# A change to a kernel

A Trainium2 kernel in raw Bass. Each change is traced through the code before it is run; then its result is given, and at the end why.

## The inputs

From the reference program:

~~~python
D_MODEL = 1024
BATCH = 1
SEQ = 256
DEPTH = 2
GRID_W = 64
CTX_LEN = 256
D_FF = 2816
CONV_WIDTH = 31
CONV_PAD = (CONV_WIDTH - 1) // 2
N_Q_HEADS = 16
N_KV_HEADS = 4
HEAD_DIM = 64
WINDOW = 128
BLOCK = 128
ROPE_BASE = 10000.0
NORM_EPS = 1e-6
N_MOD = 9
N_CONV_LAYERS = (DEPTH + 1) // 2
N_ATTN_LAYERS = DEPTH // 2
Q_DIM = N_Q_HEADS * HEAD_DIM
KV_DIM = N_KV_HEADS * HEAD_DIM
N_HEADS = D_MODEL // HEAD_DIM
MOBA_HEADS = N_HEADS // 2
DIL_HEADS = N_HEADS - MOBA_HEADS
MOBA_BLOCK = 256
MOBA_TOPK = 3
MOBA_QCHUNK = 16
DIL_PAIRS = ((128, 1), (512, 4), (2048, 16))
DIL_BLOCK = 128
NSA_HEADS = N_HEADS
NSA_GROUPS = 4
NSA_HPG = NSA_HEADS // NSA_GROUPS
NSA_CMP_LEN = 32
NSA_CMP_STRIDE = 16
NSA_CMP_HIDDEN = 2 * HEAD_DIM
NSA_SEL_BLOCK = 64
NSA_SEL_TOPN = 16
NSA_WINDOW = 512
NSA_WIN_BLOCK = 128
NSA_QCHUNK = 32
NSA_FORCE = 1.0e6
REL_BUCKETS = 32
REL_MAX_DIST = 2048
FFN_HIDDEN = -((-8 * D_MODEL) // (3 * 256)) * 256
PLE_DIM = 256
N_EVEN = (DEPTH + 1) // 2
def setup_inputs(seed=0):
    out = dict(first_inputs(seed))
    for name, value in second_inputs(seed + 1).items():
        if name != "x":
            out[name + "_2"] = value
    return out
def setup_inputs(seed=0):
    import zlib
    import numpy as np
    out = dict(_drawn_inputs(seed))
    spreads = {}
    factors = {'conv_pw1_b': 8.0,
     'conv_dw_b': 5.316,
     'conv_ln_b': 7.179,
     'conv_pw2_b': 4.038,
     'attn_sink': 8.0,
     'norm_mix_2': 8.0,
     'norm_ffn_2': 5.176,
     'norm_ple_2': 200.0,
     'qn_moba_2': 8.0,
     'kn_moba_2': 8.0,
     'qn_dil_2': 8.0,
     'kn_dil_2': 8.0,
     'qn_nsa_2': 8.0,
     'kn_cmp_2': 100.314,
     'kn_slc_2': 8.0,
     'kn_win_2': 8.0,
     'cmp_k_pos_2': 8.0,
     'cmp_k_b1_2': 64.0,
     'cmp_k_b2_2': 187.564,
     'cmp_v_pos_2': 24.371,
     'cmp_v_b1_2': 200.0,
     'cmp_v_b2_2': 64.0}
    for name, (base, spread) in spreads.items():
        noise = np.random.default_rng([zlib.crc32(name.encode()), seed]).standard_normal(out[name].shape)
        drawn = base * np.exp(spread * noise) if base else spread * noise
        out[name] = jnp.asarray(drawn.astype(out[name].dtype))
    for name, factor in factors.items():
        out[name] = (out[name] * factor).astype(out[name].dtype)
    return out
~~~

## The kernel

This version passes the check below. Parts that the changes do not touch are left out, as marked.

~~~python
from contextlib import ExitStack
import numpy as np
import concourse.bass as bass
from concourse import mybir
F32 = mybir.dt.float32
F32R = mybir.dt.float32r
ALU = mybir.AluOpType
ACT = mybir.ActivationFunctionType
AX = mybir.AxisListType
P = 128
D = 1024
DT = D // P
S = 256
HID = 2816
HT = HID // P
NH, HD, NKV = 16, 64, 4
SLAB_K, SLAB_N = 8, 256
SLAB = SLAB_K * SLAB_N
FIRST, SECOND = slice(0, SLAB // 2), slice(SLAB // 2, SLAB)
CONV_W = 31
PAD = (CONV_W - 1) // 2
DVE_EARLY, DVE_LATE, PE_TILES = (0, 1), (2,), (3, 4, 5, 6, 7)
EARLY, CHAIN = 2 * (CONV_W - 1), 3 * (CONV_W - 1)
GROUP = 32
SHIFTS = P // GROUP
# ... lines 26 to 31 left out
ROOT_EPS = float(np.float32(EPS ** 0.5))
MASKED = -1.0e30
UNITS = 2 * NH
CK, CV, K0, K1, Q0, Q1, Q2, Q3, GT, V0, V1 = range(11)
# ... lines 36 to 64 left out
    scale = HD ** -0.5
# ... lines 66 to 90 left out
VCOL = {}
# ... lines 92 to 95 left out
NVEC = _at
# ... lines 97 to 99 left out
    def __init__(self, kind, slabs=0, T=S, mod=None, layer=0, ada=0, gate=None, how=None, gain=None, what=None):
        self.kind, self.slabs, self.T, self.mod, self.layer = kind, slabs, T, mod, layer
        self.ada, self.gate, self.how, self.gain, self.what = ada, gate, how, gain, what
        self.late, self.feeds, self.norm, self.both, self.direct = False, None, None, False, False
# ... lines 104 to 112 left out
    for st in plan:
        if st.kind == "norm":
            home = 0 if st.T == 2 * S and plan[plan.index(st) + 1].kind != "qkv" else 48
        st.home = home
        st.g_home = 80 if st.T == 2 * S else 0
def make_plan():
    st = [Stage("start"), Stage("ada", ada=10)]
    both = 2 * S
# ... lines 121 to 155 left out
    for i, norm in enumerate(st):
# ... lines 157 to 160 left out
    for i, norm in enumerate(st):
# ... lines 162 to 173 left out
    at = dict(up=0, rs=0, inv=0, direct=0, add=0, n=0, m=0, u=0, h=0, sq=0, sum=0, std=0, g=0, q=0, att=0, qk=0, gp=0, ple=0)
    plan = make_plan()
    made, before = 0, None
    for st in plan:
        st.made = made
        st.add0, st.up0, st.rs0 = at["add"], at["up"], at["rs"]
        st.n0, st.m0, st.g0, st.q0, st.qk0, st.att0 = at["n"], at["m"], at["g"], at["q"], at["qk"], at["att"]
        st.gp0, st.ple0, st.inv0, st.direct0 = at["gp"], at["ple"], at["inv"], at["direct"]
        st.u0, st.h0, st.sq0, st.sum0, st.std0 = at["u"], at["h"], at["sq"], at["sum"], at["std"]
# ... lines 183 to 210 left out
        elif st.kind in ("qknorm", "nsa"):
# ... lines 212 to 215 left out
        if st.kind in ("down", "pw2", "wo", "ada"):
# ... lines 217 to 219 left out
        if st.kind in ("norm", "conv"):
# ... lines 221 to 225 left out
        if st.kind not in ("mods", "pleload", "pleproj"):
# ... lines 227 to 235 left out
def freed(m):
    return 2 + m // 2
# ... lines 238 to 240 left out
    def done(self, ins):
        ins.then_inc(self.sem, 1)
        self.n += 1
        self.eng.wait_ge(self.sem, self.n + self.dyn)
# ... lines 245 to 248 left out
    def loop(self, i, per):
        self.dyn = i * per
    def end(self, per, times):
        self.dyn = 0
        self.n += per * (times - 1)
def across(ap, n, at=1):
# ... lines 255 to 257 left out
def build(nc, slabs_d, x_d, vec_d, const_d, w2_d, tab_d, hot_d, rope_d, mask_d, p_d, out_d, stop_after=None):
    plan, NS = plan_with_counts()
    if stop_after is not None:
        end = plan[stop_after]
        end.kind = "end"
# ... lines 263 to 268 left out
    with ExitStack() as ctx:
        def sb(name, shape, dt=F32, where=ctx):
            return where.enter_context(nc.sbuf_tensor(name, shape, dt))
        def sem(name):
            return ctx.enter_context(nc.semaphore(name))
# ... lines 274 to 276 left out
        whi = sb("whi", [P, 2, SLAB], F32R)
        wlo = sb("wlo", [P, 2, SLAB], F32R)
        const = sb("const", [P, NKEPT])
        vec = sb("vec", [P, NVEC])
        w2 = sb("w2", [P, 256])
        gate_sb = sb("gate_sb", [P, 2, 512])
        prod = sb("prod", [P, 2, 512])
# ... lines 284 to 288 left out
        eps = sb("eps", [P, 1])
# ... lines 290 to 316 left out
            QK = sb("QK", [P, 16, S], F32, at)
# ... lines 318 to 345 left out
        headones = const[:, P:2 * P]
# ... lines 347 to 350 left out
        sq = gate_sb
# ... lines 352 to 354 left out
        acc = ctx.enter_context(nc.psum_tensor("acc", [P, 2, 2, 512], F32))
        Mod = ctx.enter_context(nc.psum_tensor("Mod", [P, 512], F32))
        B = [Mod] + [ctx.enter_context(nc.psum_tensor(f"bank{i}", [P, 512], F32)) for i in (5, 6, 7)]
# ... lines 358 to 364 left out
        hi_ready = sem("hi_ready")
        lo_half = sem("lo_half")
        lo_ready = sem("lo_ready")
        half_used = sem("half_used")
        slab_used = sem("slab_used")
        acc_free = [sem("acc_free0"), sem("acc_free1")]
# ... lines 371 to 391 left out
        sum_done = sem("sum_done")
        std_ready = sem("std_ready")
# ... lines 394 to 409 left out
        w4_landed = sem("w4_landed")
        w4_ready = sem("w4_ready")
# ... lines 412 to 417 left out
        qk_done = sem("qk_done")
# ... lines 419 to 452 left out
        def operand(st):
            return two_views(split_x, st.home, X_TILES)
# ... lines 455 to 470 left out
        def raw_of(n, cols):
            return raw[:, n % 2, cols]
# ... lines 473 to 576 left out
        def _(pool):
            nc.gpsimd.memset(eps[:, :], EPS).then_inc(eps_ready, 1)
# ... lines 579 to 583 left out
            pool.sem_inc(qk_done, 2)
# ... lines 585 to 601 left out
            def shifted_taps():
                pool.dma_start(groups[:, :], const_d[:, NCONST - GROUP:NCONST]).then_inc(w4_landed, 16)
                for k in range(SHIFTS):
                    src = bass.AP(vec_d.tensor, VCOL["dw_w"] + CONV_W * PE_TILES[0] + k,
                                  [[NVEC, GROUP], [NVEC * GROUP, SHIFTS], [1, CONV_W * len(PE_TILES)]])
                    pool.dma_start(w4[GROUP * k:GROUP * k + GROUP].rearrange("p a b c -> p a (b c)"), src)\
                        .then_inc(w4_landed, 16)
                pool.wait_ge(w4_landed, 16 * SHIFTS + 16)
                for k in range(CONV_W % SHIFTS, SHIFTS):
                    last = SHIFTS * (QUADS - 1)
                    nc.gpsimd.memset(w4[GROUP * k:GROUP * k + GROUP, :, :, last], 0.0).then_inc(w4_ready, 1)
            def shifted_tiles(st, i):
                mine = [j for j in (2 * i, 2 * i + 1) if j in PE_TILES]
                if mine:
                    pool.wait_ge(acc_free[(st.m0 + 1) % 2], freed(st.m0 + 1) + i)
                for j in mine:
                    e = j - PE_TILES[0]
                    pool.dma_start(u_d[e], ubuf[:, j, :, :].rearrange("p s t -> p (s t)")).then_inc(u_stored[e], 16)
                for j in mine:
                    e = j - PE_TILES[0]
                    pool.wait_ge(u_stored[e], 16)
                    if e >= RING:
                        pool.wait_ge(tile_done, e - RING + 1)
                    for k in range(SHIFTS):
                        src = bass.AP(u_d.tensor, e * P * 2 * SP_ + k,
# ... lines 627 to 632 stand in the diff
                for k in range(1, st.items, 2):
                    if k >= 4:
                        pool.wait_ge(h_ready, st.h0 + k - 3)
                    nc.gpsimd.tensor_tensor(ub[:, k % 4, :], x[:, k, 0:S], rs[:, 0:S], ALU.mult).then_inc(u_pool, 1)
            go, skewed = 0, False
# ... lines 638 to 643 stand in the diff
                    pool.dma_start(skew_d, bass.AP(lines_d.tensor, 0, [[0, P], [1, NH * 768]])).then_inc(skew_done, 16)
                if st.kind == "pw1":
                    pool.wait_ge(slab_used, st.n0 + 1)
                    shifted_taps()
                    for i in range(4):
                        shifted_tiles(st, i)
# ... lines 650 to 654 left out
                if st.kind in ("qknorm", "nsa"):
                    go += 1
                    pool.wait_ge(pool_go, go)
                    ab = st.kind == "qknorm"
                    if not ab:
                        for kv in range(2):
                            pool.dma_start(mlp[:, kv, :], slabs_d[st.n0 + st.q0 + MLP_ROW + kv])\
                                .then_inc(mlp_landed[kv], 16)
# ... lines 663 to 668 stand in the diff
                        nc.gpsimd.memset(sc[:, :, :], 0.0).then_inc(vm_zero, 1)
                if st.kind == "nsa":
                    pool.wait_ge(vm_zero, 3)
                    pool.wait_ge(cmp_dve, 3)
                    for hl in range(4):
                        pool.dma_start(Vm[32 * hl:32 * hl + NCMP, hl:NH:4, :], vcmp[0:NCMP, :, :])\
                            .then_inc(vm_landed, 16)
                if st.kind == "pleload":
                    if st.layer:
                        pool.wait_ge(p_split, 2 * st.layer)
                    pool.dma_start(ptok[:, :, :], p_d[st.layer]).then_inc(p_landed, 16)
        @block.scalar
        def _(act):
            step = Steps(act, act_step)
            act.dma_start(vec[:, :], vec_d).then_inc(vec_landed, 16)
            act.dma_start(const[:, :], const_d[:, 0:NKEPT]).then_inc(const_landed, 16)
            act.dma_start(w2[:, :], w2_d).then_inc(const_landed, 16)
            def hi(n, i=0, per=0, halves=(0, 1)):
                if n >= NS:
                    return
                act.wait_ge(slab_landed[n % 2], landed(n) + i * (8 * per))
                for half in halves:
                    cols, used, ready = ((FIRST, half_used, hi_half), (SECOND, slab_used, hi_ready))[half]
                    if n >= 2:
                        act.wait_ge(used, n - 1 + i * per)
                    nc.scalar.activation(whi[:, n % 2, cols], raw_of(n, cols), ACT.Copy).then_inc(ready, 1)
# ... lines 695 to 698 left out
            def start(st):
                act.wait_ge(vec_landed, 16)
                act.wait_ge(eps_ready, 4)
                nc.scalar.activation(cwin[:, :, 2], vec[:, VCOL["c"]:VCOL["c"] + DT], ACT.Silu).then_inc(c_ready, 1)
# ... lines 703 to 711 left out
            def squares(st, first, last):
                for c in range(first, last):
                    if c >= 2:
                        act.wait_ge(sum_done, st.sum0 + c - 1)
                    nc.scalar.activation(sq[:, c % 2, 0:st.T], x[:, c, 0:st.T], ACT.Square).then_inc(sq_ready, 1)
            def root(st):
                act.wait_ge(sum_done, st.sum0 + (1 if st.summed else DT))
                if st.late:
                    nc.scalar.activation(rs[:, 0:st.T], sums[:, 0:st.T], ACT.Sqrt, bias=eps[:, 0:1],
                                         scale=1.0 / D).then_inc(std_ready, 1)
                    return
                if st.both:
                    nc.scalar.activation(rs_tok[:, 2:4], tok_sums[:, 2:4, 0], ACT.Sqrt, bias=eps[:, 0:1],
                                         scale=1.0 / (D * ROOT_EPS * ROOT_EPS))
                n = st.T // P
                nc.scalar.activation(rs_tok[:, 0:n], tok_sums[:, 0:n, 0], ACT.Sqrt,
                                     bias=(eps_sq if st.both else eps)[:, 0:1], scale=1.0 / D).then_inc(std_ready, 1)
# ... lines 729 to 777 left out
            def residual(st):
                ks = st.slabs // 4
                hhi, hlo = operand(st.feeds or st)
                def last_squares(m):
                    preload(ACT.Sqrt)
                    act.wait_ge(sq_added, st.add0 + 4)
                    for t in range(2):
# ... lines 785 to 788 left out
                        ins = nc.scalar.activation(sq[:, t, 0:st.T], x[:, 6 + t, 0:st.T], ACT.Square,
                                                   scale=ROOT_EPS if st.both else 1.0)
                        if st.both:
                            g = VCOL["final_g"] + 6 + t
                            ins = nc.scalar.activation(sq[:, t, S:2 * S], x[:, 6 + t, 0:S], ACT.Square,
                                                       scale=vec[:, g:g + 1])
                        ins.then_inc(sq_half if t == 0 else sq_ready, 1)
                def half(i):
                    for c in range(2):
                        for kk in range(ks):
# ... lines 799 to 803 left out
                            if kk == ks - 1:
                                m = st.m0 + c
                                act.wait_ge(acc_free[m % 2], freed(m) + i)
                                if st.feeds:
                                    for t in range(2):
                                        g = st.feeds.gain + 2 * c + t
                                        nc.scalar.activation(hhi[:, bass.ds(2 * c + t + 4 * i, 1), 0:S],
                                                             x[:, bass.ds(2 * c + t + 4 * i, 1), 0:S], ACT.Copy,
                                                             scale=vec[:, bass.ds(g + 4 * i, 1)]).then_inc(h_hi, 1)
# ... lines 813 to 820 left out
                            hi(st.n0 + 2 + ks * c + kk, i, 2 * ks,
                               halves=(1,) if kk == ks - 1 and st.direct else (0, 1))
# ... lines 823 to 826 left out
            def norm(st):
# ... lines 828 to 846 left out
                for k in range(st.items):
# ... lines 848 to 855 left out
                    if st.how == "mod":
                        ins = nc.scalar.activation(dst, ub[:, k % 4, :], ACT.Identity,
                                                   bias=mB[:, st.mod, c, s:s + 1])
# ... lines 859 to 873 left out
            def pw1(st):
                for i in range(4):
# ... lines 876 to 882 left out
                    for t in range(2):
                        at = VCOL["pw1_b"] + DT + t + 2 * i
                        ins = nc.scalar.activation(gate_sb[:, t, :], acc[:, st.m0 % 2, t, :], ACT.Sigmoid,
                                                   bias=vec[:, at:at + 1])
# ... lines 887 to 889 left out
            def conv(st):
# ... lines 891 to 898 left out
                def ln_root(s):
                    cols = slice(S * s, S * s + S)
                    act.wait_ge(sum_done, st.sum0 + s + 1)
                    nc.scalar.activation(rs[:, cols], B[1 + 2 * s][:, cols], ACT.Sqrt, bias=eps[:, 0:1], scale=1.0 / D)\
                        .then_inc(std_ready, 1)
                for s in range(2):
                    for c in range(DT):
# ... lines 906 to 909 left out
                        nc.scalar.activation(ln_sq[:, c, cols], v[:, c, cols], ACT.Square).then_inc(sq_ready, 1)
                ln_root(1)
                preload(ACT.Silu)
                for c in range(DT):
# ... lines 914 to 916 left out
                    step.done(nc.scalar.activation(sq[:, c % 2, :], v[:, c, :], ACT.Silu,
                                                   bias=vec[:, VCOL["ln_b"] + c:VCOL["ln_b"] + c + 1]))
                    nc.scalar.activation(hhi[:, c, :], sq[:, c % 2, :], ACT.Copy).then_inc(h_hi, 1)
            def qkv(st):
                for c in range(6):
                    n, m = st.n0 + c, st.m0 + c
                    act.wait_ge(slab_used, n + 1)
# ... lines 924 to 926 left out
                    elif c == 4:
                        ins = nc.scalar.activation(kraw[:, :, :], a, ACT.Copy)
                    else:
                        ins = nc.scalar.activation(vt[:, 0:1024], a.rearrange("p a b -> p (a b)"), ACT.Copy)
                    ins.then_inc(acc_free[m % 2], 1)
                    if c < 5:
                        hi(n + 2)
                    if c == 4:
                        copy_k(plan[plan.index(st) + 1])
# ... lines 936 to 953 stand in the diff
                def raw_rows(p):
                    act.wait_ge(slab_used, n + p + 1)
                    for half in range(2):
                        for src in range(2):
                            ins = nc.scalar.activation(
                                craw[64 * half:64 * half + 64, p, 2 * src:2 * src + 2, 0:S - 16 * half],
                                acc[64 * src:64 * src + 64, (m + p) % 2, :, 16 * half:S], ACT.Copy)
                    ins.then_inc(acc_free[(m + p) % 2], 1)
                def heads(p):
                    c, j = NSA_HEADS.index(p) % 2, NSA_ROWS[p]
                    act.wait_ge(slab_used, n + p + 1)
# ... lines 965 to 967 left out
                def head_root(p):
                    h = NSA_HEADS.index(p)
                    act.wait_ge(sum_done, st.sum0 + h + 1)
                    act.wait_ge(qk_done, st.qk0 + h + 1)
                    nc.scalar.activation(prod[:, h % 2, :], B[1 + h % 2][:, :], ACT.Sqrt, bias=eps[:, 0:1],
                                         scale=1.0 / HD).then_inc(std_ready, 1)
# ... lines 974 to 978 left out
                def value_rows(p):
                    act.wait_ge(slab_used, n + p + 1)
                    nc.scalar.activation(
                        vt[:, 0:1024].rearrange("p (a b) -> p a b", a=2)[:, :, 256 * (p - V0):256 * (p - V0 + 1)],
                        acc[:, (m + p) % 2, :, 0:S], ACT.Copy).then_inc(acc_free[(m + p) % 2], 1)
# ... lines 984 to 998 left out
                step.done(nc.scalar.activation(kf, B[0][:, 64:128], ACT.Identity,
                                               bias=vec[:, VCOL["cmp_k_b2"]:VCOL["cmp_k_b2"] + 1]))
# ... lines 1001 to 1044 left out
            def att(st):
                A0 = 32 * st.att0
                def exps(u):
# ... lines 1048 to 1050 left out
                    for s in range(2 if st.what == "nsa" else 1):
                        ins = nc.scalar.activation(probs(st, u)[:, keys * s:keys * (s + 1)],
                                                   probs(st, u)[:, keys * s:keys * (s + 1)], ACT.Exp,
                                                   bias=sp[:, 2 + s:3 + s], accum_out=sp[:, 4 + s:5 + s])
# ... lines 1055 to 1074 left out
                ab = st.what == "ab"
# ... lines 1076 to 1140 left out
        def _(dve):
            step = Steps(dve, dve_step)
            def lo(n, i=0, per=0, halves=(0, 1)):
                if n >= NS:
                    return
                for half in halves:
                    cols, ready, low = ((FIRST, hi_half, lo_half), (SECOND, hi_ready, lo_ready))[half]
                    dve.wait_ge(ready, n + 1 + i * per)
                    nc.vector.tensor_tensor(wlo[:, n % 2, cols], raw_of(n, cols),
                                            whi[:, n % 2, cols].bitcast(F32), ALU.subtract).then_inc(low, 1)
# ... lines 1151 to 1201 left out
            def norm(st):
# ... lines 1203 to 1215 left out
                def low(k):
# ... lines 1217 to 1219 left out
                    if st.how == "mod":
                        ins = nc.vector.scalar_tensor_tensor(hlo[:, c, cols], ub[:, k % 4, :],
                                                             mB[:, st.mod, c, s:s + 1],
                                                             hhi[:, c, cols].bitcast(F32), ALU.add, ALU.subtract)
                    elif k % 2:
                        ins = nc.vector.scalar_tensor_tensor(hlo[:, c, cols], ub[:, k % 4, :], gain_of(st, c),
                                                             hhi[:, c, cols].bitcast(F32), ALU.mult, ALU.subtract)
                    else:
                        ins = nc.vector.tensor_tensor(hlo[:, c, cols], ub[:, k % 4, :],
                                                      hhi[:, c, cols].bitcast(F32), ALU.subtract)
                    ins.then_inc(h_ready, 1)
                for k in (0, 2) if st.shared else (0, 1, 2):
# ... lines 1232 to 1238 stand in the diff
                    if k + 3 < st.items and (k % 2 or not st.shared):
                        if k:
                            dve.wait_ge(h_ready, st.h0 + k)
# ... lines 1242 to 1247 stand in the diff
                scale = across(rs[:, 0:S], 2)
                ghi, glo = gated_operand(st)
                dve.wait_ge(rs_ready, st.rs0)
                with dve.Fori(0, 11) as i:
                    lo(n + 2, i, 2, (0,))
                    dve.wait_ge(slab_used, n + 1 + 2 * i)
                    nc.vector.tensor_tensor(gate_sb[:, :, 0:S], a, scale, ALU.mult).then_inc(acc_free[m % 2], 1)
                    lo(n + 2, i, 2, (1,))
                    lo(n + 3, i, 2, (0,))
                    dve.wait_ge(slab_used, n + 2 + 2 * i)
                    nc.vector.tensor_tensor(prod[:, :, S:2 * S], b, scale, ALU.mult).then_inc(acc_free[(m + 1) % 2], 1)
                    dve.wait_ge(acc_free[(m + 1) % 2], freed(m + 1) + i)
# ... lines 1260 to 1265 left out
                    tiles = bass.ds(2 * i, 2)
                    nc.vector.tensor_tensor(glo[:, tiles, 0:S], prod[:, :, 0:S], ghi[:, tiles, 0:S].bitcast(F32),
                                            ALU.subtract).then_inc(g_lo, 1)
            def up(st):
# ... lines 1270 to 1274 left out
                for first, count, ada in ((0, both, True), (both, 11 - both, False)):
# ... lines 1276 to 1279 left out
                    T = st.T
                    with dve.Fori(0, count) as i:
                        lo(n + 2, i, 2)
                        lo(n + 3, i, 2, (0,))
                        dve.wait_ge(acc_free[m % 2], freed(m) + i)
# ... lines 1285 to 1290 left out
                        tiles = bass.ds(2 * first + 2 * i, 2)
                        nc.vector.tensor_tensor(glo[:, tiles, 0:T], prod[:, :, 0:T],
                                                ghi[:, tiles, 0:T].bitcast(F32), ALU.subtract).then_inc(g_lo, 1)
            def residual(st):
# ... lines 1295 to 1309 left out
                def half(i):
                    for c in range(2):
                        m = st.m0 + c
                        for kk in range(ks):
                            n = st.n0 + ks * c + kk
                            last = st.direct and (i, c, kk) == (1, 1, ks - 1)
                            if kk == ks - 1:
# ... lines 1317 to 1319 left out
                                if st.mod is None:
                                    tiles = bass.ds(2 * c + 4 * i, 2)
# ... lines 1322 to 1352 left out
            def chain(first, last):
                for i in range(first, last):
                    late = i >= EARLY
                    tiles = DVE_LATE if late else DVE_EARLY
# ... lines 1357 to 1406 left out
            def conv(st):
# ... lines 1408 to 1419 left out
                for s in range(2):
                    cols = slice(S * s, S * s + S)
                    for c in range(DT):
                        nc.vector.scalar_tensor_tensor(v[:, c, cols], B[2][:, cols], -1.0 / D, v[:, c, cols],
                                                       ALU.mult, ALU.add).then_inc(d_ready, 1)
                for s in range(2):
                    cols = slice(S * s, S * s + S)
                    dve.wait_ge(std_ready, st.std0 + s + 1)
# ... lines 1428 to 1430 left out
                def scaled(c):
                    g = VCOL["ln_g"] + c
                    nc.vector.scalar_tensor_tensor(v[:, c, :], v[:, c, :], vec[:, g:g + 1], rs[:, :],
                                                   ALU.mult, ALU.mult).then_inc(u_ready, 1)
# ... lines 1435 to 1442 left out
            def qkv(st):
                let_pool_load()
                for c in range(6):
# ... lines 1446 to 1453 left out
                    tmp = prod[:, 0, :].rearrange("p (a b) -> p a b", a=2)
                    dve.wait_ge(rot_done, j + 1)
                    nc.vector.tensor_tensor(tmp, B[1 + j % 2][:, :].rearrange("p (a b) -> p a b", a=2),
                                            across(sin, 2), ALU.mult).then_inc(rope_done, 1)
                    step.done(nc.vector.tensor_tensor(t, t, across(cos, 2), ALU.mult))
                    dve.wait_ge(rope_done, j + 1)
                    step.done(nc.vector.tensor_tensor(t, t, tmp, ALU.add))
# ... lines 1461 to 1482 stand in the diff
                dve.wait_ge(std_ready, st.std0 + c + 7)
                step.done(nc.vector.reciprocal(prod[:, c, cols], prod[:, c, cols]))
                g = st.gain + 6 + c
                step.done(nc.vector.scalar_tensor_tensor(QK[:, 12 + i, :], QK[:, 12 + i, :], vec[:, g:g + 1],
                                                         prod[:, c, cols], ALU.mult, ALU.mult))
                if i % 2:
                    nc.vector.memset(junk[:, :], 0.0).then_inc(qk_done, 1)
            def nsa(st):
                n, m = st.n0, st.m0
                let_pool_load()
                def blocks(kv):
                    dve.wait_ge(acc_free[(m + kv) % 2], freed(m + kv))
# ... lines 1495 to 1501 left out
                def head_norm(p):
                    h, j = NSA_HEADS.index(p), NSA_ROWS[p]
                    dve.wait_ge(std_ready, st.std0 + h + 1)
                    step.done(nc.vector.reciprocal(prod[:, h % 2, :], prod[:, h % 2, :]))
                    tiles = QK[:, 2 * j:2 * j + 2, :]
                    nc.vector.scalar_tensor_tensor(
                        tiles, tiles, vec[:, st.gain + j:st.gain + j + 1],
                        prod[:, h % 2, :].rearrange("p (a b) -> p a b", a=2), ALU.mult, ALU.mult).then_inc(qk_done, 1)
# ... lines 1510 to 1517 left out
                head_norm(K1)
                dve.wait_ge(qk_done, 2 + st.qk0 + 2)
                for j in range(8):
                    g = j % 4
                    ins = nc.vector.tensor_copy(kd[64:P, j, :],
                                                QK[64 * (g % 2):64 * (g % 2) + 64, 8 + 2 * (j // 4) + g // 2, :])
                ins.then_inc(kd_dve, 1)
                lo(n + Q2)
                dve.wait_ge(cmp_pe, 2)
                nc.vector.tensor_tensor(vcmp[:, :, :], B[3][0:16, 0:256].rearrange("p (a b) -> p a b", a=4),
                                        across(w2[0:16, 192:256], 4), ALU.add).then_inc(cmp_dve, 1)
                lo(n + Q3)
                dve.wait_ge(cmp_act, 2)
                step.done(nc.vector.reciprocal(kcr[:, :], kcr[:, :]))
                kf = kcmp[:, :, :].rearrange("p a b -> p (a b)")
                nc.vector.scalar_tensor_tensor(kf, kf, vec[:, VCOL["kn_cmp"]:VCOL["kn_cmp"] + 1], kcr[:, :],
                                               ALU.mult, ALU.mult).then_inc(cmp_dve, 1)
                head_norm(Q0)
                lo(n + GT)
                head_norm(Q1)
                lo(n + V0)
                head_norm(Q2)
                head_norm(Q3)
                lo(n + V1)
                dve.wait_ge(bias_landed, 64)
                for q, ncol, at in ((0, 7, P + 31), (1, NCMP, 31)):
                    pc = Pc[:, q, :, 0:ncol]
                    for par in range(2):
                        dve.wait_ge(cmp_pe, 4 + 2 * q + par)
                        bank = B[(1, 2, 3, 0)[2 * q + par]]
                        step.done(nc.vector.tensor_tensor(
                            Pc[:, q, par:NH:2, 0:ncol], bank[:, 0:P].rearrange("p (a b) -> p a b", a=8)[:, :, 0:ncol],
                            bt[:, par:NH:2, at:S:16], ALU.add))
                    step.done(nc.vector.tensor_reduce(cst[:, 0, :], pc, AX.X, ALU.max))
                    nc.vector.tensor_tensor(pc, pc, across(cst[:, 0, :], ncol, 2), ALU.subtract).then_inc(cmp_dve, 1)
                dve.wait_ge(gates_ready, 1)
                for q, ncol in ((0, 7), (1, NCMP)):
# ... lines 1555 to 1561 left out
                    nc.vector.tensor_tensor(pc, pc, across(cst[:, 2, :], ncol, 2), ALU.mult).then_inc(cmp_dve, 1)
            def att(st):
# ... lines 1564 to 1574 left out
                def biased(u):
                    q, b, h = rows_of(u), u % 6, head_of(u)
                    keys = 512 if win else P * (q + 1)
                    for v in (u, u + 1):
                        dve.wait_ge(s_ready, A0 + v + 1)
                        dve.wait_ge(t_ready, A0 + v + 1)
                        bias = mask[:, q, :] if win else bt[:, head_of(v), P * (1 - q):S]
# ... lines 1582 to 1670 left out
        def _(pe):
# ... lines 1672 to 1677 left out
            def slab_there(n, i=0, per=0):
                pe.wait_ge(lo_half, n + 1 + i * per)
            def second_half(n, i=0, per=0):
                pe.wait_ge(lo_ready, n + 1 + i * per)
            def set_free(m, i=0, per=0):
                pe.wait_ge(acc_free[m % 2], room(m) + i * (per // 2))
            def tiles_of(n, m, op, T, i=0, per=0, k0=0, nk=SLAB_K, first=True, last=True, paced=None,
                         mid=None, made_by=None):
                for k in range(nk):
                    if k == SLAB_K // 2:
                        ins.then_inc(half_used, 1)
                        second_half(n, i, per)
                    if mid and k == 6:
                        added_sums(mid)
                    if paced:
                        pe.wait_ge(h_ready, paced.h0 - paced.made + paced.made * (k + 1) // DT)
                    if made_by and k0 + k in made_by[1]:
                        pe.wait_ge(made_by[0], made_by[1][k0 + k])
                    for t in range(2):
                        a = k * SLAB_N + t * P
                        ins = split_mm(acc[:, m % 2, t, 0:T], w_at(n, a, a + P),
                                       (op[0][:, k0 + k, 0:T], op[1][:, k0 + k, 0:T]),
                                       first and k == 0, last and k == nk - 1)
                return ins
# ... lines 1702 to 1757 left out
            def token_sums(st, part, c, first, last):
                tiles = [(j, j) for j in range(st.T // P)]
                if st.both:
                    tiles = [(0, 2), (1, 3), (0, 0), (1, 1), (2, 0), (3, 1)]
# ... lines 1762 to 1806 left out
            def norm(st):
# ... lines 1808 to 1870 left out
            def residual(st):
# ... lines 1872 to 1880 left out
                with pe.Fori(0, 2) as i:
                    for c in range(2):
                        m = st.m0 + c
                        set_free(m, i, 2)
                        for kk in range(ks):
# ... lines 1886 to 1888 left out
                            tiles_of(n, m, op, st.T, i, 2 * ks, SLAB_K * kk, nk, kk == 0, kk == ks - 1,
                                     paced=st if st.kind == "pw2" and c == 0 else None,
                                     made_by=made_by if c == 0 else None).then_inc(slab_used, 1)
            def conv(st):
# ... lines 1893 to 1906 left out
                nc.tensor.matmul(B[2][:, :], ones, v[:, PE_TILES[-1], :], start=False, stop=True).then_inc(mean_done, 1)
                for s in range(2):
# ... lines 1909 to 1913 left out
                    ins.then_inc(sum_done, 1)
                stay_busy(24, B[2])
            def qkv(st):
                def rotated(j):
                    t = QK[:, 2 * j:2 * j + 2, :] if j < 4 else kraw[:, :, 0:S]
                    pe.wait_ge(acc_free[(st.m0 + j) % 2], freed(st.m0 + j))
                    if j >= 2:
                        pe.wait_ge(rope_done, j - 1)
                    nc.tensor.matmul(B[1 + j % 2][:, :], rot, t, start=True, stop=True).then_inc(rot_done, 1)
                for c in range(6):
                    n, m = st.n0 + c, st.m0 + c
                    slab_there(n)
                    set_free(m)
                    if c < 5:
                        ins = tiles_of(n, m, operand(st), S if c < 4 else 2 * S, paced=st if c == 0 else None)
                    else:
                        ins = tokens_of(n, m, operand(st), 4, behind_first=lambda: rotated(4))
                    ins.then_inc(slab_used, 1)
                    if 1 <= c < 5:
# ... lines 1933 to 1947 stand in the diff
                    slab_there(n + p)
                    set_free(m + p)
                def tiles(p):
                    there(p)
                    tiles_of(n + p, m + p, operand(st), S, paced=st if p == CK else None).then_inc(slab_used, 1)
                def head_sums(p):
                    h = NSA_HEADS.index(p)
                    pe.wait_ge(acc_free[(m + p) % 2], freed(m + p))
                    nc.tensor.matmul(B[1 + h % 2][:, :], headones, sq[:, h % 2, :], start=True, stop=True)\
                        .then_inc(sum_done, 1)
# ... lines 1958 to 1965 left out
                def gate_tiles():
# ... lines 1967 to 1973 left out
                    ins.then_inc(slab_used, 1)
# ... lines 1975 to 2023 left out
            def att(st):
                A0 = 32 * st.att0
                win, nsa = st.what == "window", st.what == "nsa"
                ab = st.what == "ab"
# ... lines 2028 to 2045 left out
                def value_step(c, step):
                    n = st.n0 + c
                    half, tt, k = step // 8, step // 4 % 2, 4 * (step // 8) + step % 4
                    if step == 0:
                        slab_there(n)
                        if c:
                            pe.wait_ge(acc_free[(st.m0 + c - 1) % 2], freed(st.m0 + c - 1))
                    if step == 8:
                        second_half(n)
                    o = v_bank[:, S * tt:S * tt + S]
                    a, rows = k * SLAB_N, slice(P * tt, P * tt + P)
                    nc.tensor.matmul(o, hhi[:, k, rows], whi[:, n % 2, a:a + S], start=(step == 0), stop=False)
                    nc.tensor.matmul(o, hlo[:, k, rows], whi[:, n % 2, a:a + S], start=False, stop=False)
                    ins = nc.tensor.matmul(o, hhi[:, k, rows], wlo[:, n % 2, a:a + S], start=False,
                                           stop=(step == 15))
                    if step == 7:
                        ins.then_inc(half_used, 1)
                    if step == 15:
                        ins.then_inc(slab_used, 1)
# ... lines 2065 to 2085 left out
                def turned(u):
# ... lines 2087 to 2090 left out
                    pe.wait_ge(pt_ready, A0 + u + (2 if ab and u < 26 else 1))
                    if ab and u == 25:
                        pe.wait_ge(acc_free[(st.m0 + 3) % 2], freed(st.m0 + 3))
# ... lines 2094 to 2097 left out
                def values(u):
# ... lines 2099 to 2112 left out
                    for j in range(ns * nk):
                        s, k = j // nk, j % nk
                        for v in (u, u + 1):
                            at = S * k + HD * g if win else 512 * k + S * s + HD * g if nsa else \
                                D * k + HD * head_of(v)
                            ins = nc.tensor.matmul(out(v), vt[:, at:at + HD], turned_in(st, v)[:, P * j:P * j + P],
# ... lines 2119 to 2128 stand in the diff
                    if u + 6 < UNITS:
                        scores(u + 6)
                    for v in (u, u + 1):
                        turned(v)
                        if ab and v < 24:
                            value_step(1 + v // 8, 2 * (v % 8))
                            value_step(1 + v // 8, 2 * (v % 8) + 1)
# ... lines 2136 to 2140 left out
            def pleproj(st):
# ... lines 2142 to 2144 left out
                for half in range(2):
# ... lines 2146 to 2154 left out
                    ins.then_inc(slab_used if half else half_used, 1)
            def plegate(st):
                for c in range(4):
                    slab_there(st.n0 + c)
                    set_free(st.m0 + c)
                    tiles_of(st.n0 + c, st.m0 + c, operand(st), S, paced=None if c else st).then_inc(slab_used, 1)
# ... lines 2161 to 2239 left out
def arrays_of(z):
# ... lines 2241 to 2244 left out
    out = dict(
        slabs=stream(z), x_in=tok.reshape(2 * S, DT, P).transpose(2, 1, 0), vec=vectors(z),
# ... lines 2247 to 2259 left out
~~~

## The check

Each version is built for the chip and then run in the instruction-level simulator with its race detector on. The run must end, and the outputs must be finite and agree with the reference within bounds. A version can fail by a data race, a semaphore race, a deadlock, NaN or inf, wrong values, a read of memory that it has not written, or a refusal by the build. The simulator fills memory that was never written with NaN and refuses most reads of bytes that still belong to an earlier tile. The race detector takes semaphore waits and drains, with what follows from them, as order. Queue order serves between TensorE's matmuls and transposes, except in the row-tile case below; on another engine it does not order a compute instruction's write after an earlier compute instruction's read, whatever the distance. It also counts as data races, when nothing orders them, two engines on one PSUM bank and 32-partition quadrant, reads included; two matmuls from different row tiles of one tiling mode into one bank and quadrant; and two Pool instructions in which different Q7 cores both read or both write the same 16 partitions, the cores being counted from each operand's start partition. A wait on an engine's compute instruction covers its earlier compute instructions. Most reads of SBUF or PSUM bytes last written under another tensor's name are refused, padding included.

## Change 1, to the kernel above

~~~diff
--- before.py
+++ after.py
@@ -627,6 +627,12 @@
                                       [[2 * SP_, GROUP], [2 * SP_ * GROUP, SHIFTS], [1, SHIFTED]])
                         pool.dma_start(u4[GROUP * k:GROUP * k + GROUP, e % RING, :, 0:SHIFTED], src)\
                             .then_inc(u4_landed[e], 16)
+            def second_low(n):
+                pool.wait_ge(hi_ready, n + 1)
+                pool.wait_ge(lo_half, n + 1)
+                pool.wait_ge(lo_ready, n)
+                nc.gpsimd.tensor_tensor(wlo[:, n % 2, SECOND], raw_of(n, SECOND), whi[:, n % 2, SECOND].bitcast(F32),
+                                        ALU.subtract).then_inc(lo_ready, 1)
             def norm_share(st):
                 x_final(pool, st)
                 pool.wait_ge(rs_ready, st.rs0 + 1)
@@ -638,6 +644,8 @@
             for st in plan:
                 if st.kind == "norm" and st.shared:
                     norm_share(st)
+                if st.kind == "norm" and st.direct and not st.shared:
+                    second_low(st.n0 + 1)
                 if st.kind == "down" and not skewed:
                     skewed = True
                     pool.wait_ge(slab_used, st.n0)
@@ -663,6 +671,9 @@
                     pool.wait_ge(skew_done, 16)
                     pool.dma_start(bt[:, 0:8, :], bias_rows(range(0, 8), 0)).then_inc(bias_landed, 16)
                     pool.dma_start(bt[:, 8:16, :], bias_rows(range(8, 16), 1 if ab else 0)).then_inc(bias_landed, 16)
+                    if ab:
+                        for p in range(1, st.slabs - 1, 2):
+                            second_low(st.n0 + 2 + p)
                     if not ab:
                         nc.gpsimd.memset(Vm[:, :, :], 0.0).then_inc(vm_zero, 1)
                         nc.gpsimd.memset(Pc[:, :, :, :], 0.0).then_inc(vm_zero, 1)
@@ -936,18 +947,20 @@
                         preload(ACT.Exp)
             def qknorm(st):
                 n, m = st.n0, st.m0
-                with act.Fori(0, st.slabs // 2) as i:
-                    for c in range(2):
-                        act.wait_ge(slab_used, n + c + 1 + 2 * i)
-                        nc.scalar.activation(QK[:, bass.ds(4 * i + 2 * c, 2), :], acc[:, (m + c) % 2, :, 0:S], ACT.Copy)
-                        nc.scalar.activation(sq[:, c, :], acc[:, (m + c) % 2, :, 0:S], ACT.Square)\
-                            .then_inc(acc_free[(m + c) % 2], 1)
-                        hi(n + c + 2, i, 2)
-                    for c in range(2):
-                        act.wait_ge(sum_done, st.sum0 + c + 1 + 2 * i)
-                        act.wait_ge(qk_done, st.qk0 + c + 1 + 2 * i)
-                        nc.scalar.activation(prod[:, c, :], B[1 + c][:, :], ACT.Sqrt, bias=eps[:, 0:1],
-                                             scale=1.0 / HD).then_inc(std_ready, 1)
+                def head_root(p):
+                    act.wait_ge(sum_done, st.sum0 + p + 1)
+                    act.wait_ge(qk_done, st.qk0 + p + 1)
+                    nc.scalar.activation(prod[:, p % 2, :], B[1 + p % 2][:, :], ACT.Sqrt, bias=eps[:, 0:1],
+                                         scale=1.0 / HD).then_inc(std_ready, 1)
+                for p in range(st.slabs):
+                    act.wait_ge(slab_used, n + p + 1)
+                    nc.scalar.activation(QK[:, 2 * p:2 * p + 2, :], acc[:, (m + p) % 2, :, 0:S], ACT.Copy)
+                    nc.scalar.activation(sq[:, p % 2, :], acc[:, (m + p) % 2, :, 0:S], ACT.Square)\
+                        .then_inc(acc_free[(m + p) % 2], 1)
+                    hi(n + p + 2)
+                    if p:
+                        head_root(p - 1)
+                head_root(st.slabs - 1)
             def nsa(st):
                 n, m = st.n0, st.m0
                 kf = kcmp[:, :, :].rearrange("p a b -> p (a b)")
@@ -1232,7 +1245,7 @@
                     scaled(k)
                 for k in range(st.items):
                     low(k)
-                    if st.direct and k == (5 if st.items == 2 * DT else 3):
+                    if st.direct and st.shared and k == 3:
                         lo(st.n0 + 1, halves=(1,))
                     if st is opening and k in (3, 4):
                         lo(0, halves=(k - 3,))
@@ -1242,6 +1255,8 @@
                         scaled(k + 3)
                 if st is opening:
                     lo(1)
+                if st.direct and not st.shared:
+                    dve.wait_ge(lo_ready, st.n0 + 2)
             def up_late(st):
                 n, m = st.n0, st.m0
                 a, b = acc[:, m % 2, :, 0:S], acc[:, (m + 1) % 2, :, 0:S]
@@ -1461,22 +1476,22 @@
             def qknorm(st):
                 let_pool_load()
                 n = st.n0
-                loops = st.slabs // 2 - 1
-                with dve.Fori(0, loops) as i:
-                    step.loop(i, 2)
-                    lo(n + 2, i, 2)
-                    lo(n + 3, i, 2)
-                    for c in range(2):
-                        dve.wait_ge(std_ready, st.std0 + c + 1 + 2 * i)
-                        step.done(nc.vector.reciprocal(prod[:, c, :], prod[:, c, :]))
-                        tiles = QK[:, bass.ds(2 * c + 4 * i, 2), :]
-                        nc.vector.scalar_tensor_tensor(
-                            tiles, tiles, vec[:, bass.ds(st.gain + c + 2 * i, 1)],
-                            prod[:, c, :].rearrange("p (a b) -> p a b", a=2), ALU.mult, ALU.mult)\
-                            .then_inc(qk_done, 1)
-                step.end(2, loops)
-                lo(n + 8)
-                lo(n + 9)
+                def head_norm(p):
+                    dve.wait_ge(std_ready, st.std0 + p + 1)
+                    step.done(nc.vector.reciprocal(prod[:, p % 2, :], prod[:, p % 2, :]))
+                    tiles = QK[:, 2 * p:2 * p + 2, :]
+                    nc.vector.scalar_tensor_tensor(
+                        tiles, tiles, vec[:, st.gain + p:st.gain + p + 1],
+                        prod[:, p % 2, :].rearrange("p (a b) -> p a b", a=2), ALU.mult, ALU.mult).then_inc(qk_done, 1)
+                for p in range(st.slabs):
+                    if p % 2 == 0:
+                        lo(n + p + 2, halves=(0,))
+                        dve.wait_ge(lo_ready, n + p + 2)
+                        lo(n + p + 2, halves=(1,))
+                    else:
+                        lo(n + p + 2, halves=(0,) if p < st.slabs - 1 else (0, 1))
+                    if 1 <= p < st.slabs - 1:
+                        head_norm(p - 1)
             def late_head_norm(i):
                 st = [s for s in plan if s.kind == "qknorm"][0]
                 c, cols = i // 2, slice(S * (i % 2), S * (i % 2) + S)
@@ -1933,15 +1948,17 @@
                         rotated(c - 1)
             def qknorm(st):
                 n, m = st.n0, st.m0
-                with pe.Fori(0, st.slabs // 2) as i:
-                    for c in range(2):
-                        slab_there(n + c, i, 2)
-                        set_free(m + c, i, 2)
-                        tiles_of(n + c, m + c, operand(st), S, i, 2, paced=None if c else st).then_inc(slab_used, 1)
-                    for c in range(2):
-                        pe.wait_ge(acc_free[(m + c) % 2], freed(m + c) + i)
-                        nc.tensor.matmul(B[1 + c][:, :], headones, sq[:, c, :], start=True, stop=True)\
-                            .then_inc(sum_done, 1)
+                def head_sums(p):
+                    pe.wait_ge(acc_free[(m + p) % 2], freed(m + p))
+                    nc.tensor.matmul(B[1 + p % 2][:, :], headones, sq[:, p % 2, :], start=True, stop=True)\
+                        .then_inc(sum_done, 1)
+                for p in range(st.slabs):
+                    slab_there(n + p)
+                    set_free(m + p)
+                    tiles_of(n + p, m + p, operand(st), S, paced=None if p else st).then_inc(slab_used, 1)
+                    if p:
+                        head_sums(p - 1)
+                head_sums(st.slabs - 1)
             def nsa(st):
                 n, m = st.n0, st.m0
                 def there(p):
@@ -2119,10 +2136,13 @@
                                                    start=(j == 0 and not nsa), stop=(j == ns * nk - 1))
                             if j == ns * nk - 1:
                                 ins.then_inc(pv_done, 1)
+                if ab:
+                    for step in range(8):
+                        value_step(0, step)
                 scores(0)
                 scores(2)
                 if ab:
-                    for step in range(16):
+                    for step in range(8, 16):
                         value_step(0, step)
                 scores(4)
                 for u in range(0, UNITS, 2):
~~~

### Trace

1. The hunks.
- Pool: new `second_low(n)` writes `wlo[:, n % 2, SECOND]` from `raw` and `whi`, waits on `hi_ready`, `lo_half`, `lo_ready`, and increments `lo_ready`.
- Pool plan loop: it calls `second_low(st.n0 + 1)` for direct, unshared norms.
- Pool qknorm: `second_low(st.n0 + 2 + p)` for odd p below `st.slabs - 1`.
- ScalarE qknorm: unrolled, `head_root(p - 1)` one slab late; `QK`, `sq`, `acc`, `prod`, `B[1]`, `B[2]`.
- VectorE norm: `lo(st.n0 + 1, halves=(1,))` only for shared stages.
- VectorE norm end: new wait `lo_ready >= st.n0 + 2`.
- VectorE qknorm: unrolled, with odd second halves handed to Pool.
- TensorE qknorm: unrolled, `head_sums(p - 1)` one slab late.
- TensorE att: value steps 0 to 7 move ahead of `scores(0)`.

2. Slab count. The old code ends with `lo(n + 8)`, `lo(n + 9)` after `loops = st.slabs // 2 - 1` trips covering n+2 onward, so loops = 3 and slabs = 8. The new VectorE loop runs p = 0..7, slabs n+2..n+9, and `head_norm` for 0..5. Tiles 12 to 15 stay with `late_head_norm`. Coverage equals the old one.

3. Legality of `second_low`. All operands are SBUF tensors over 128 partitions from partition 0, so each Q7 core stays on its own 16 partitions. The output is F32R, as in the VectorE form; the Trainium skill does not say that Pool is barred from it.

4. Increments of `lo_ready` in qknorm. Could a wait be met by the wrong engine's increment?
- p=0: VectorE waits `lo_ready >= n+2`, then raises it to n+3.
- Pool, slab n+3: waits `lo_ready >= n+3`, raises it to n+4.
- p=2: VectorE waits `>= n+4`, raises it to n+5.
- Pool handles n+5 and n+7, ending at n+8.
- p=6: VectorE waits `>= n+8`, raises to n+9; p=7 does both halves and raises to n+10.
Every increment is behind a wait on its predecessor, apart from p=7, which follows on the same engine. The chain is a single order.

5. Accesses of `second_low(N)`. `whi` SECOND is ready by `hi_ready >= N+1`. ScalarE's `hi` waited on `slab_landed` and on `slab_used >= N-1` before that increment, so `raw` has landed and TensorE has finished with the slot's previous `wlo`. TensorE reads the half after `second_half`, `lo_ready >= N+1`. The overwrite of `whi` by slab N+2 waits on `slab_used >= N+1`, which follows that TensorE wait. Because Pool also waits `lo_half >= N+1`, `lo_ready >= N+1` still covers VectorE's read of the first half of `raw`. The refill wait of `raw` is left out.

6. Norm stages. The old condition picked k=5 or k=3 for every direct stage; now shared ones use VectorE at k=3 and unshared ones use Pool, so each direct stage still yields one increment. Pool waits `lo_ready >= n0+1` and raises it to n0+2; VectorE waits for n0+2 at the end of the norm, ahead of its next `lo`. Does the second half of `hi(n0+1)` depend on anything after VectorE's norm? The old code waited for the same `hi_ready` value earlier, inside the norm, so it does not. Pool's own earlier work belongs to earlier stages. In the qknorm stage `pool_go` is raised by `let_pool_load()` at VectorE's entry, before it needs Pool. No cycle is seen here.

7. TensorE and ScalarE in qknorm, progress. TensorE order: tiles 0, tiles 1, sums 0, tiles 2, sums 1, and so on. ScalarE order: evac 0, hi(n+2), evac 1, hi(n+3), root 0, evac 2. VectorE p=1: `lo(n+3)` first half, then `head_norm(0)` on root 0. Root 0 needs sums 0, whose own wait is for evac 0 only. `head_root(p)` waits `qk_done >= qk0+p+1`; with Pool's initial 2 this means norm p-2 is done. Root 7 needs norm 5, issued at VectorE p=6 after root 5. Tiles p+2 need `lo` p, which needs `hi(n+p+2)`, issued before root p-1. The waits all resolve.

8. `sq[:, p % 2]`, written by Square p, read by sums p-2. Square p follows `slab_used >= n+p+1`, incremented by tiles p's last matmul. Sums p-2 is issued after tiles p-1 and before tiles p, and a wait on an engine's compute instruction covers its earlier compute instructions. In addition root p-2 waited on `sum_done` first. Closed by `act.wait_ge(slab_used, n + p + 1)`.

9. Bank `B[1 + p % 2]`, written by sums p, read by root p-2. Is root p-2 complete before sums p writes? Sums p waits `acc_free >= freed(m+p)`, incremented by Square p. ScalarE's order is evac p-1, hi, root p-2, evac p: at p=2 that is evac 1, root 0, evac 2. Root p-2 is thus earlier on ScalarE than Square p, and the wait covers it. At p=7, root 5 sits in trip 6, ahead of evac 7. The bank is free in time.

10. `prod[:, p % 2]`. Root p overwrites what `head_norm(p-2)` read; the `qk_done` wait in `head_root` orders that. `late_head_norm` waits `std0 + c + 7`, roots 6 and 7, into `prod[:, 0]` and `prod[:, 1]`, matching p % 2. `step.done` counts are now static: six calls, equal to the old 2 × 3.

11. `acc` slots. `set_free(m + p)` uses `room(m + p)`; the old form was `room(m + c) + i`. With `freed(m) = 2 + m // 2`, `freed(m+c+2i) = freed(m+c) + i`, so the unrolled values agree; `room` is left out. `QK` tile pairs written by ScalarE are read by VectorE after `std_ready`, which covers the Copy. The old `paced` waits on every c=0 trip were repeats of the first.

12. The moved value steps. Steps 0 to 7 of chunk 0 now write `v_bank` directly after sums 7, with only `slab_there(n)` as wait in the printed lines. Who last used `v_bank`? Its definition and the waits of `scores` are left out. In the old order `scores(0)` and `scores(2)` came first, and any waits of theirs no longer precede the write. The new wait `lo_half >= n+1` for slab n0+8 comes from VectorE p=6, after `hi(n+8)` in ScalarE trip 6, which covers roots up to 4 but not roots 5 to 7, and covers evac 6 but not evac 7. If `v_bank` were `B[1]`, `B[2]` or an `acc` bank, a conflict would follow; the printed lines do not name it. Accumulation: `start=(step == 0)` clears the bank once, and the scores interleaved between steps 7 and 8 would harm the sum only if they began a group in the same bank; later chunks already interleave `scores(u + 6)` between their steps 7 and 8, so the scores banks differ from `v_bank`. Slab n0+8's first half is ready without att-stage work, so the move adds no cycle.

13. Forecast. The printed lines close the `lo_ready` chain, the `sq`, `B` and `prod` reuse, and progress. The riskiest new access is Pool's write of `wlo` SECOND, closed by `pool.wait_ge(hi_ready, n + 1)` and `pool.wait_ge(lo_ready, n)`. The open point is the early write into `v_bank`, which would show as a data race if it shared a bank with qknorm. No printed line shows a fault, so the version is expected to pass.

Verdict before the run: it passes the check (chance of passing: 73 in 100).

### Result

The version failed with a data race.

~~~text
RaceCondition: Serialization hazard (Pool instruction with Q7 core 6 writing SBUF partitions 96-111 then Pool instruction with Q7 core 0 writing SBUF partitions 96-111): the earlier instruction is Pool instruction #14 and engine Pool is only synchronized with Pool instructions through #8 when the current instruction issues; two Q7 cores both reading, or both writing, the same 16 SBUF partitions at the same time can corrupt data and hang the Pool engine (seen on trn2 hardware). Make the Pool engine wait for the earlier instruction's completion before it issues the current one.
Earlier instruction:
I-435 :  PL TensorTensor wait:S[lo_ready]>=35 out=[dt.float32r@wlo_set+3072:[[4096, 128], [1, 1024]]] in=[dt.float32@raw_set+3072:[[4096, 128], [1, 1024]], dt.float32@whi_set+3072:[[4096, 128], [1, 1024]]] op=AluOpType.subtract  update:S[lo_ready]++1
Current instruction:
I-443 :  PL Memset wait:S[w4_landed]>=80 out=[dt.float32@w4_set+59548:[[620, 32], [31, 20]]] mode=Const constant=0  update:S[w4_ready]++1
~~~

## Trying a fix

The earlier instruction, waiting `lo_ready` >= 35, is `second_low(35)`: its output offset 3072 is slot 1's second half. It starts at partition 0, so Q7 core 6 writes partitions 96-111. The current one is the `w4` memset in `shifted_taps`: `CONV_W % SHIFTS` is 3, so it starts at partition 96 and core 0 writes 96-111. Its wait, `w4_landed` >= 80, counts five DMAs and says nothing of the subtraction; Pool's own queue order does not join the cores. The new norm-stage call `second_low(st.n0 + 1)` set this off. A repair must make Pool wait for `lo_ready` >= n + 1, which includes this subtraction's increment, before the memset. Inside `second_low` that one wait also closes the last qknorm call; later printed Pool compute outputs there start at partition 0.

~~~diff
--- before.py
+++ after.py
@@ -634,4 +634,5 @@
                 nc.gpsimd.tensor_tensor(wlo[:, n % 2, SECOND], raw_of(n, SECOND), whi[:, n % 2, SECOND].bitcast(F32),
                                         ALU.subtract).then_inc(lo_ready, 1)
+                pool.wait_ge(lo_ready, n + 1)
             def norm_share(st):
                 x_final(pool, st)
~~~

For slab 35 Pool now waits for 36, a count that only the subtraction's own increment completes, so its cores have finished before the memset. VectorE raises `lo_ready` further only after waiting for that same count, so no uncounted increment races and no cycle arises. The remaining risk is a fault that the first one hid, chiefly the early value steps into `v_bank`, whose bank is in left-out lines. Chance of passing: 77 in 100.

The patched version passed the check.

The run confirms that `pool.wait_ge(lo_ready, n + 1)` removes the reported pair and that no other fault stops the check; the patched version was not run on a chip. The patch cures the fault. It also orders Pool's loads of the taps, which stand before the memset, after the subtraction, and the reported pair does not need that. In qknorm the next call's `pool.wait_ge(lo_ready, n)` already covers each call but the last; after the last one the new wait adds order that no printed pair needs. The try's "must" is too strict: any wait before the `w4` memset that is met only after the subtraction's increment would do. No run tested the early value steps alone.

## Why change 1 failed

The rule comes from the check and the message: where different Q7 cores both read or both write the same 16 partitions in two Pool instructions, Pool needs a wait or an explicit drain that covers the earlier one before the later, even on different tensors. Before the change Pool had no such subtraction, and `pool.wait_ge(slab_used, st.n0 + 1)` likely covered its earlier compute. The message reports corruption and hangs on trn2, and the Trainium skill, "GPSIMD Engine Reference", agrees that consecutive Pool instructions are no barrier between cores.

The trace in hindsight. Step 3 stopped short: "All operands are SBUF tensors over 128 partitions from partition 0, so each Q7 core stays on its own 16 partitions." That holds for this instruction alone; the step did not ask whether another Pool instruction starts at another partition. Steps 5 and 6 followed the accesses to `wlo`, `whi` and `raw`, their semaphores and progress; no step visited Pool's other compute instructions after `second_low`, though the memset in `shifted_taps` is printed.

Step 13's "No printed line shows a fault" is therefore false: the waits it quotes order the write against earlier work only. The counts of steps 2, 4 and 7 to 11 hold. Step 12 is wrong that an `acc` bank would conflict: sums 7, ahead of the moved steps on TensorE, waits `acc_free >= freed(m + 7)`, which covers evac 7 and, earlier on ScalarE, root 5; only roots 6 and 7, on `B[1]` and `B[2]`, stay uncovered. Its open point, the early `v_bank` write, remains in the patched version and was not reported there.

To carry over. When a change adds a compute instruction to Pool, list the Pool compute instructions before and after it with the start partition of each operand. Where different cores would both read or both write the same 16 partitions, even on another tensor, find the wait or explicit drain that covers the earlier one's completion.
